# A change to a kernel

A Trainium2 kernel in raw Bass. Each change is traced through the code before it is run; then its result is given, and at the end why.

## The inputs

From the reference program:

~~~python
D_MODEL = 1024
BATCH = 1
SEQ = 256
DEPTH = 2
HEAD_DIM = 64
NSA_HEADS = 8
NSA_GROUPS = 2
NSA_HPG = NSA_HEADS // NSA_GROUPS
CMP_LEN = 32
CMP_STRIDE = 16
CMP_HIDDEN = 256
SEL_BLK = 64
N_SEL = 16
WINDOW = 512
DSA_HEADS = 8
DSA_KV_RANK = 128
IDX_HEADS = 8
IDX_DIM = 64
DSA_TOPK = 256
DIFF_HEADS = 8
DIFF_DIM = 64
D_FF = 4 * D_MODEL
NUM_BUCKETS = 32
MAX_DISTANCE = 128
REL_HEADS = NSA_HEADS + DSA_HEADS
QBLK = 128
N_EVEN = (DEPTH + 1) // 2
N_ODD = DEPTH // 2
ALPHA = (2 * DEPTH) ** 0.25
BETA = (8 * DEPTH) ** -0.25
NEG_INF = -1e30
BIG = 1e9
EPS = 1e-5
NSA_Q = NSA_HEADS * HEAD_DIM
NSA_KV = 2 * NSA_GROUPS * HEAD_DIM
NSA_GATE = NSA_HEADS * 3
DSA_Q = DSA_HEADS * HEAD_DIM
EVEN_SIZES = (NSA_Q, NSA_KV, NSA_KV, NSA_KV, NSA_GATE, DSA_Q, DSA_KV_RANK, IDX_HEADS * IDX_DIM, IDX_DIM, IDX_HEADS)
EVEN_IN = sum(EVEN_SIZES)
EVEN_OUT = NSA_Q + DSA_HEADS * HEAD_DIM
ODD_IN = 3 * DIFF_HEADS * 2 * DIFF_DIM
ODD_OUT = DIFF_HEADS * 2 * DIFF_DIM
DEPTH_2 = 1
CONV_W = 5
def setup_inputs(seed=0):
    out = dict(first_inputs(seed))
    for name, value in second_inputs(seed + 1).items():
        if name != "x":
            out[name + "_2"] = value
    return out
def setup_inputs(seed=0):
    import zlib
    import numpy as np
    out = dict(_drawn_inputs(seed))
    spreads = {}
    factors = {'nsa_pe_k': 19.988,
     'dsa_kv_norm': 8.0,
     'diff_subln': 8.0,
     'dn_out_norm_2': 11.687,
     'q_norm_2': 27.356,
     'k_norm_2': 27.284,
     'norm_mix_post_2': 3.6,
     'norm_mlp_pre_2': 13.642,
     'norm_mlp_post_2': 51.804}
    for name, (base, spread) in spreads.items():
        noise = np.random.default_rng([zlib.crc32(name.encode()), seed]).standard_normal(out[name].shape)
        drawn = base * np.exp(spread * noise) if base else spread * noise
        out[name] = __import__('jax').numpy.asarray(drawn.astype(out[name].dtype))
    for name, factor in factors.items():
        out[name] = (out[name] * factor).astype(out[name].dtype)
    return out
~~~

## The kernel

This version passes the check below. Parts that the changes do not touch are left out, as marked.

~~~python
import math
from contextlib import ExitStack
from functools import partial
import numpy as np
import concourse.bass as bass
from concourse import mybir
F32 = mybir.dt.float32
F32R = mybir.dt.float32r
ALU = mybir.AluOpType
ACT = mybir.ActivationFunctionType
AX_X = mybir.AxisListType.X
ROOTS = "natural_log_exp_and_others"
P = 128
D = 1024
KT = D // P
SEQ = 256
QT = SEQ // P
# ... lines 18 to 44 left out
def tok(t):
    return slice(t * P, (t + 1) * P)
def half_cols(half):
    return slice(half * 512, (half + 1) * 512)
# ... lines 49 to 57 left out
    at = np.where(dist >= 0, t5_bucket(dist), NUM_BUCKETS)
# ... lines 59 to 88 left out
        np.eye(P, dtype=np.float32), turn(inputs["c"]), turn(inputs["ada_b"]), turn(inputs["ln_g"]),
# ... lines 90 to 92 left out
class Signal:
    def __init__(self, nc, ctx, engine):
        self.nc, self.ctx, self.engine = nc, ctx, engine
# ... lines 96 to 104 left out
    def up(self, *name):
        self.counts[self.on] += 1
        if name:
            self.also(*name)
        return self.sems[self.on], 1
    def also(self, *name):
        here = (self.sems[self.on], self.counts[self.on])
        assert self.counting or self.told[name][1] == here[1], name
        self.told[name] = here
    def at(self, *name):
        return self.told.get(name, (None, 1)) if self.counting else self.told[name]
    def now(self):
        return self.sems[self.on], self.counts[self.on]
# ... lines 118 to 122 left out
    def up(self, name):
        if name not in self.sems:
            self.sems[name] = self.ctx.enter_context(self.nc.semaphore(f"in_{name}"))
        self.counts[name] = self.counts.get(name, 0) + 1
        return self.sems[name], 16
    def at(self, name, times=1):
        return self.sems.get(name), 16 * times
# ... lines 130 to 136 left out
    def take(self, e, name, signal, *told, hold=False):
        i = self.free.pop(0)
        if self.emptied[i] is not None:
            of, what = self.emptied[i]
            e.wait_ge(*of.at(*what))
        self.emptied[i] = (signal, told)
        self.by_name[name] = i
        if not hold:
            self.free.append(i)
        return self.t[i]
# ... lines 147 to 150 left out
    def of(self, name):
        return self.t[self.by_name.get(name, 0)]
# ... lines 153 to 158 left out
        self.at, self.top = 0, 0
    def take(self, name, *shape, rows=P, dtype=F32, at=None):
        n = int(np.prod(shape))
        if at is None:
            at, self.at = self.at, self.at + -(-n // 8) * 8
        assert self.base + 4 * (at + n) <= self.end, (name, at, n, (self.end - self.base) // 4)
        self.top = max(self.top, at + n)
        t = self.nc.alloc_sbuf_tensor_at(name, [P, n], dtype, offset=self.base + 4 * at)
        a = t[0:rows, :]
        if len(shape) == 2:
            return a.rearrange("p (a b) -> p a b", a=shape[0])
        if len(shape) == 3:
            return a.rearrange("p (a b c) -> p a b c", a=shape[0], b=shape[1])
        return a
# ... lines 173 to 207 left out
    name, layer, kind, at, n = piece
# ... lines 209 to 212 left out
def program(nc, I, out):
    ctx = ExitStack()
    with ctx:
        mem = Memory(nc)
        pe, act, vec, pool = (Signal(nc, ctx, n) for n in ("tensor", "scalar", "vector", "gpsimd"))
        landed = Landed(nc, ctx)
        ps = Banks(nc, ctx)
        cols_t = mem.take("cols", N_COLS)
        ident = cols_t[:, 0:P]
        ones = mem.take("ones", P)
        eps5 = mem.take("eps5", 1)
        eps6 = mem.take("eps6", 1)
# ... lines 225 to 236 left out
        x_tok = mem.take("x_tok", QT, D)
# ... lines 238 to 256 left out
        bias = mem.take("bias", 16, SEQ)
# ... lines 258 to 311 left out
        after = late_at + (6 + 2 * LEVELS) * P
# ... lines 313 to 321 left out
        MLP2 = OUT2 + 4
# ... lines 323 to 410 left out
        def rsqrt(e, dst, src, scale, eps, *told):
            n = src.shape[0]
            e.activation(dst, src, ACT.Ln, bias=eps[0:n, 0:1], scale=scale).then_inc(*act.up())
            e.wait_ge(*act.now())
            e.activation(dst, dst, ACT.Exp, scale=-0.5).then_inc(*act.up(*told))
# ... lines 416 to 452 left out
        def ada_put(e, l, j):
# ... lines 454 to 460 left out
            else:
                which = {0: 0, 1: 1, 3: 2, 4: 3}[part]
# ... lines 463 to 605 left out
        def pair_copy(e, dst, name, i0, scale=1.0):
# ... lines 607 to 626 left out
        def ev_scalar(e):
# ... lines 628 to 632 left out
            for k in range(4):
                e.activation(hT[:, k, :], hT[:, k, :], ACT.Identity, bias=mod_cols[:, 1, k:k + 1],
                             scale=mod_cols[:, 0, k:k + 1]).then_inc(*act.up())
# ... lines 636 to 654 left out
            e.activation(iw, ps.of("iw")[:, 0:16].rearrange("p (t n) -> p t n", t=QT), ACT.Copy,
                         scale=8 ** -0.5 * 64 ** -0.5).then_inc(*act.up("iw"))
# ... lines 657 to 715 left out
        def ev_vector(e):
# ... lines 717 to 736 left out
            e.wait_ge(*landed.at("xT"))
# ... lines 738 to 747 left out
            e.wait_ge(*landed.at("kvn"))
# ... lines 749 to 766 left out
            for j in range(8):
# ... lines 768 to 770 left out
                for t, c in PARTS:
# ... lines 772 to 774 left out
                    else:
                        e.wait_ge(*vec.at("isc", j - 1, t))
                        e.scalar_tensor_tensor(isc[:, c], r_, iw[:, t, j:j + 1], isc[:, c], ALU.mult, ALU.add).then_inc(
# ... lines 778 to 792 left out
            e.tensor_scalar(gates, gates, 1.0, None, ALU.add).then_inc(*vec.up())
# ... lines 794 to 803 left out
            for par in range(2):
                e.wait_ge(*pe.at("cmp", par))
                e.scalar_tensor_tensor(pc[:, par::2, 0:NCMP], ps.of(("cmp", par))[:, 0:SEQ].rearrange("p (a n) -> p a n", n=32)[:, :, 0:NCMP],
                                       1.0, bc[:, par::2, :], ALU.mult, ALU.add).then_inc(*vec.up("cmp", par))
# ... lines 808 to 815 left out
            e.tensor_reduce(cst[:, 1, :], z, AX_X, ALU.add).then_inc(*vec.up())
# ... lines 817 to 826 left out
        def compress_gpsimd(e, kv):
# ... lines 828 to 831 left out
            e.tensor_scalar(g_, g_, 0.044715, 1.0, ALU.mult, ALU.add).then_inc(*pool.up())
# ... lines 833 to 836 left out
        def ev_gpsimd(e):
# ... lines 838 to 852 left out
            e.wait_ge(*landed.at("bias", 2))
            e.tensor_copy(bc[:, 0:8, 0:first], bias[:, 0:8, P + CMP_LEN - 1::CMP_STRIDE]).then_inc(*pool.up())
            e.tensor_copy(bc[:, 8:16, :], bias[:, 0:8, CMP_LEN - 1::CMP_STRIDE][:, :, 0:NCMP]).then_inc(*pool.up("bc"))
# ... lines 856 to 870 left out
        def unit_logits_vector(e, u, bias0, bias1, slot_free):
# ... lines 872 to 875 left out
            e.tensor_tensor_reduce(z[:, 0:P], b[:, 0:P], bias0, -1.0, -REPLACED, ALU.add, ALU.min, st[:, 0:1]).then_inc(*vec.up())
            e.tensor_tensor_reduce(z[:, P:UC], b[:, P:UC], bias1, -1.0, -REPLACED, ALU.add, ALU.min, st[:, 1:2]).then_inc(
# ... lines 878 to 914 left out
        def out_multiply(e, tag, c, src, t, first, last):
            w_ = weights(c)
            for kk, (h_, l_) in enumerate(src):
                for half in range(2):
                    cs = half_cols(half)
                    m = split_mm(e, ps.of((tag, t, half))[:, :], (h_[:, tok(t)], l_[:, tok(t)]),
                                 (w_[0][:, kk, cs], w_[1][:, kk, cs]), first and kk == 0, last and kk == KW - 1)
                    if last and kk == KW - 1 and half == 0:
                        m.then_inc(*pe.up("out_half", tag, t))
# ... lines 924 to 929 left out
        def out_tail(e, tag, cs, srcs, second=None):
            for t in range(QT):
                if t == 0:
                    e.wait_ge(*low_made(cs[0]))
                out_multiply(e, tag, cs[0], srcs[0], t, False, False).then_inc(*pe.up("tail", tag, t))
                if t == QT - 1:
                    pe.also("used", cs[0])
                if t == 0:
                    e.wait_ge(*low_made(cs[1]))
                    if second:
                        e.wait_ge(*second)
                out_multiply(e, tag, cs[1], srcs[1], t, False, True).then_inc(*pe.up("out", tag, t))
# ... lines 942 to 979 left out
        def attention_tensor(e):
# ... lines 981 to 1017 left out
            for step in range(2, 8 + 4):
# ... lines 1019 to 1036 left out
                if h >= 0:
                    pair = ("heads", 4 + h // 2)
                    if h % 2 == 0:
                        ps.take(e, pair, vec, "o", "dsa", 4 + h // 2, hold=True)
                        if h == 0:
                            e.wait_ge(*landed.at("w_uv"))
# ... lines 1043 to 1051 left out
        def attention_scalar(e):
            def turn_copy(u):
                unit_turn_scalar(e, u, slot_free(u, pe, "values"))
            for d in range(8):
# ... lines 1056 to 1064 left out
                if d >= 1:
                    if d < 3:
                        e.wait_ge(*pe.at("product", "dq1", d - 1))
                        e.activation(dqT[:, d + 1, :], ps.of(("dq1", d - 1))[:, 0:SEQ], ACT.Copy, scale=SCALE).then_inc(
# ... lines 1069 to 1109 left out
        def attention_vector(e):
# ... lines 1111 to 1123 left out
            def mask_bias(h):
                if h < 8:
                    if h >= 2:
                        e.wait_ge(*vec.at("z", DSA0 + h - 2))
                    e.tensor_tensor(dbias[:, h % 2, 0:P], bias[:, 8 + h, P:SEQ], taken[:, 0:P], ALU.add).then_inc(
# ... lines 1129 to 1181 left out
        def attention_gpsimd(e):
            def mask_bias(h):
                e.tensor_tensor(dbias[:, h % 2, P:UC], bias[:, 8 + h, :], taken[:, P:UC], ALU.add).then_inc(
# ... lines 1185 to 1195 left out
        def features_tensor(e, tag, t, src, by, rows=P, ready=None):
            for i in range(2):
                b = ps.take(e, ("T", tag, t, i), by[i], "h_put", tag, t, i)
                e.wait_ge(*(ready or (act, vec)[i]).at("normed", tag, t))
                for k in range(4):
                    m = e.transpose(b[:, k * P:k * P + rows], src[:, (4 * i + k) * P:(4 * i + k + 1) * P], ident[0:rows, 0:rows])
                m.then_inc(*pe.up("T", tag, t, i))
        def feature_puts(e, by, tag, t, i, dst, at, scale, shift, rows):
            e.wait_ge(*pe.at("T", tag, t, i))
            for k in range(4):
                kk = 4 * i + k
                src, o = ps.of(("T", tag, t, i))[:, k * P:k * P + rows], dst[:, kk, at:at + rows]
                if by is act:
                    if shift is None:
                        c = e.activation(o, src, ACT.Copy, scale=scale[:, kk:kk + 1])
                    else:
                        c = e.activation(o, src, ACT.Identity, bias=shift[:, kk:kk + 1], scale=scale[:, kk:kk + 1])
                elif shift is None:
                    c = e.tensor_scalar(o, src, scale[:, kk:kk + 1], None, ALU.mult)
                else:
                    c = e.tensor_scalar(o, src, scale[:, kk:kk + 1], shift[:, kk:kk + 1], ALU.mult, ALU.add)
                c.then_inc(*(by.up("h_put", tag, t, i) if k == 3 else by.up()))
        def feature_group(i, at, rows):
            return slice(None), slice(4 * i, 4 * i + 4), slice(at, at + rows)
        def feature_high(e, by, tag, t, i, dst, halves_, at, rows=P):
            grp = feature_group(i, at, rows)
            e.wait_ge(*by.at("h_put", tag, t, i))
            e.activation(halves_[0][grp], dst[grp], ACT.Copy).then_inc(*act.up("h_high", tag, t, i))
        def feature_low(e, tag, t, i, dst, halves_, at, rows=P):
# ... lines 1225 to 1228 left out
        PUTS = ((act, act), (act, vec))
# ... lines 1230 to 1239 left out
        def norm_scalar(e, tag, c0):
            g, b = mod_cols[:, 0, :], mod_cols[:, 1, :]
            for t in range(QT):
# ... lines 1243 to 1246 left out
                e.activation(n_tok[:, t, 0:512], y_tmp[:, t, 0:512], ACT.Identity, scale=rstd, bias=shift).then_inc(
# ... lines 1248 to 1258 left out
        def residual_vector(e, tag, sub, t, x_ready):
            y, st = y_tmp[:, t, :], stats[:, t, :]
            for half in range(2):
                cs = half_cols(half)
                e.wait_ge(*pe.at("out" if half else "out_half", tag, t))
                e.tensor_tensor(y[:, cs], ps.of((tag, t, half))[:, :], gate_rows[:, sub, cs], ALU.mult).then_inc(
# ... lines 1265 to 1270 left out
            e.scalar_tensor_tensor(y, x_tok[:, t, :], ALPHA, y, ALU.mult, ALU.add).then_inc(*vec.up())
            e.wait_ge(*vec.now())
            e.bn_stats(st[:, 0:6], y[:, 0:512]).then_inc(*vec.up())
            e.bn_stats(st[:, 6:12], y[:, 512:D]).then_inc(*vec.up())
            e.wait_ge(*vec.now())
            e.bn_aggr(st[:, 12:14], st[:, 0:12]).then_inc(*vec.up("var", tag, t))
        def norm_vector(e, tag, sub, x_ready, c0):
            for t in range(QT):
# ... lines 1279 to 1284 left out
                e.tensor_scalar(n_tok[:, t, 512:D], y[:, 512:D], rstd, shift, ALU.mult, ALU.add).then_inc(
# ... lines 1286 to 1292 left out
        def new_residual(e, tag, ln_uses, t):
            x_, n_ = x_tok[:, t, :], n_tok[:, t, :]
            if t == 0:
                e.wait_ge(*landed.at("ln_rows", 2 * ln_uses))
                e.wait_ge(*act.at("normed", tag, QT - 1))
            e.tensor_tensor(x_, n_, ln_rows[:, 0, :], ALU.mult).then_inc(*vec.up())
            e.wait_ge(*vec.now())
            e.tensor_tensor(x_, x_, ln_rows[:, 1, :], ALU.add).then_inc(*vec.up("x", tag, t))
# ... lines 1301 to 1331 left out
        def mlp_scalar(e, tag, base, tmp, beside={}):
            end = len(WEIGHTS)
            round_weights(e, base + 2)
            for step in range(N_UP + LAG):
                if step < N_UP:
                    r_, grp = tmp[:, step % 2, :], u_group(step)
                    round_weights(e, up_at(base, step) + 3)
                    e.wait_ge(*pe.at("up", tag, step))
                    if step >= 2:
                        e.wait_ge(*vec.at("u", tag, step - 2))
                    e.activation(r_, ps.of(("up", tag, step))[:, :], ACT.Relu).then_inc(*act.up("relu", tag, step))
                    e.wait_ge(*act.now())
                    e.activation(r_, r_, ACT.Square).then_inc(*act.up())
                    if step >= US:
                        e.wait_ge(*pe.at("down", tag, step - US))
                    e.wait_ge(*act.now())
                    e.activation(uH[grp], r_.rearrange("p (a b) -> p a b", a=KW), ACT.Copy).then_inc(*act.up("u", tag, step))
                if 0 <= step - LAG < N_UP - 2 and down_at(base, step - LAG) + 3 < end:
                    round_weights(e, down_at(base, step - LAG) + 3)
                if step in beside:
                    beside[step](e)
# ... lines 1353 to 1452 left out
        def diff_scalar(e):
            def copy_pair(i, part):
# ... lines 1455 to 1460 left out
                e.activation(dst[:, s:s + 2, :], ps.of(("pair", i, part))[:, :].rearrange("p (a b) -> p a b", a=2),
                             ACT.Copy, scale=SCALE if part == 0 else 1.0).then_inc(*act.up("pair", i, part))
# ... lines 1463 to 1465 left out
            def pair_root(i):
# ... lines 1467 to 1469 left out
                for j in range(4):
                    c = e.activation(o_tok[:, i % 2, tok(j)], ps.of(("o2", i))[:, tok(j)], ACT.Square,
                                     accum_out=o_st[:, i % 2, 0, j:j + 1])
# ... lines 1473 to 1475 left out
            def pair_high(i):
                e.wait_ge(*pe.at("o2T", i))
                e.activation(oH[:, 2 * i:2 * i + 2, :], ps.of(("o2T", i))[:, :].rearrange("p (a b) -> p a b", a=2),
                             ACT.Copy, scale=subln[:, 0:1]).then_inc(*act.up("o2_high", i))
            e.wait_ge(*vec.at("lam_before"))
            e.activation(lam_c[:, 0:2], lam_c[:, 0:2], ACT.Exp).then_inc(*act.up("lam"))
# ... lines 1482 to 1512 left out
        def diff_vector(e):
# ... lines 1514 to 1529 left out
            e.wait_ge(*landed.at("lam"))
            e.tensor_tensor(lam_p.rearrange("p (a d) -> p a d", a=2), l4[:, :, 0, :], l4[:, :, 1, :], ALU.mult).then_inc(*vec.up())
            e.wait_ge(*vec.now())
            e.tensor_reduce(lam_c[:, 0:2], lam_p.rearrange("p (a d) -> p a d", a=2), AX_X, ALU.add).then_inc(
# ... lines 1534 to 1538 left out
            e.tensor_scalar(lam_c[:, 2:3], lam_c[:, 2:3], -LAMBDA_INIT, None, ALU.add).then_inc(*vec.up("lam"))
# ... lines 1540 to 1577 left out
        mem.at = after_cols
# ... lines 1579 to 1595 left out
        mem.at = two_at
# ... lines 1597 to 1613 left out
        mem.at = phase_base + 4640
# ... lines 1615 to 1628 left out
        mem.at = after_cols
        n_end = mem.take("n_end", QT, D)
        h_end = mem.take("h_end", KT, SEQ)
        post_mlp = mem.take("post_mlp", D)
        st3 = mem.take("st3", QT, 16)
        relu_end = mem.take("relu_end", 2, 512)
        post_mix = mem.take("post_mix", D, at=after + 336)
        post = (post_mix, post_mlp)
# ... lines 1637 to 1644 left out
        def meta_norm_scalar(e):
            e.wait_ge(*landed.at("late", LATE))
            e.activation(meta_n, meta_x, ACT.Square, accum_out=rms[0:META, 0, 2:3]).then_inc(*act.up())
# ... lines 1648 to 1650 left out
            e.activation(meta_n, meta_x, ACT.Copy, scale=rms[0:META, 1, 2:3]).then_inc(*act.up("normed", "b2", 2))
# ... lines 1652 to 1661 left out
        def two_norms_scalar(e):
            for t in range(QT):
# ... lines 1664 to 1667 left out
                e.activation(n_tok[:, t, :], x_tok[:, t, :], ACT.Square, accum_out=rms[:, 0, t:t + 1]).then_inc(*act.up())
# ... lines 1669 to 1671 left out
                e.activation(n_tok[:, t, 0:512], x_tok[:, t, 0:512], ACT.Copy, scale=rms[:, 1, t:t + 1]).then_inc(
# ... lines 1673 to 1682 left out
        def two_norms_vector(e):
            for t in range(QT):
# ... lines 1685 to 1688 left out
                if t == 0:
                    e.wait_ge(*landed.at("ln_rows", 8))
# ... lines 1691 to 1693 left out
                e.scalar_tensor_tensor(x_tok[:, t, :], y, rstd, ln_rows[:, 1, :], ALU.mult, ALU.add).then_inc(*vec.up("x", "m1", t))
                e.wait_ge(*act.at("rms", t))
                e.tensor_scalar(n_tok[:, t, 512:D], x_tok[:, t, 512:D], rms[:, 1, t:t + 1], None, ALU.mult).then_inc(
# ... lines 1697 to 1722 left out
        def rows_tensor(e, kv):
            for t in (2, 0, 1):
# ... lines 1725 to 1727 left out
                for h in range(4):
                    m = e.transpose(b[0:r, tok(h)], cT[:, 4 + 4 * kv + h, rows_of(t)], ident)
# ... lines 1730 to 1736 left out
        def in_tensor(e, axial):
# ... lines 1738 to 1740 left out
            for t in range(QT):
                keep_running(e, IDLE["b2"][t], "b2", t)
                features_tensor(e, "b2", t, n_tok[:, t, :], PUTS[t])
# ... lines 1744 to 1763 left out
            pe.also("used", IN2 + 6)
# ... lines 1765 to 1773 left out
        def norm_logs(e, g4):
            for i in range(4 * g4, 4 * g4 + 4):
                e.wait_ge(*pe.at("sums", i))
                e.activation(conv[:, i, 0:L2], ps.of(("sums", i))[:, 0:L2], ACT.Ln, bias=eps6[:, 0:1]).then_inc(*act.up("ln", i))
            grp = slice(4 * g4, 4 * g4 + 4)
            e.wait_ge(*act.now())
            e.activation(conv[:, grp, 0:L2], conv[:, grp, 0:L2], ACT.Exp, scale=-0.5).then_inc(*act.up("rsqrt", g4))
        def in_scalar(e, axial):
# ... lines 1782 to 1808 left out
            e.activation(ex_row, a_log_row, ACT.Exp).then_inc(*act.up("a_log"))
            e.wait_ge(*vec.at("b_max"))
            e.activation(st2[:, :, 8:16], st2[:, :, 8:16], ACT.Exp, scale=-1.0).then_inc(*act.up("b_exp"))
            e.wait_ge(*vec.at("g_abs"))
            e.activation(st2[:, :, 16:24], st2[:, :, 16:24], ACT.Exp, scale=-1.0).then_inc(*act.up())
            e.wait_ge(*act.now())
            e.activation(st2[:, :, 16:24], st2[:, :, 16:24], ACT.Ln, bias=ones[:, 0:1]).then_inc(*act.up("g_ln"))
# ... lines 1816 to 1833 left out
        def in_vector(e, axial):
            def taps(g4):
# ... lines 1836 to 1842 left out
                for j in range(1, 5):
                    for i in group:
                        e.wait_ge(*vec.at("tap", i, j - 1))
                        e.scalar_tensor_tensor(cT[:, i, :], conv[:, i, j:j + L2], tap(i, j), cT[:, i, :], ALU.mult, ALU.add).then_inc(
# ... lines 1847 to 1862 left out
            for g4 in (1, 0):
                grp = slice(4 * g4, 4 * g4 + 4)
                e.wait_ge(*act.at("rsqrt", g4))
# ... lines 1866 to 1874 left out
            e.tensor_tensor(g_, g_, dtb_row.unsqueeze(1).broadcast_to([P, 3, 8]), ALU.add).then_inc(*vec.up())
# ... lines 1876 to 1880 left out
            e.tensor_scalar(tmp, tmp, 1.0, None, ALU.add).then_inc(*vec.up())
# ... lines 1882 to 1884 left out
            e.scalar_tensor_tensor(g_, g_, 0.0, tmp2, ALU.max, ALU.add).then_inc(*vec.up())
# ... lines 1886 to 1913 left out
        def by_half(b, rows, n, at=0, groups=4):
# ... lines 1915 to 1921 left out
        before = {(0, 0): (0, 2), (0, 1): (0, 0), (1, 1): (1, 2), (1, 0): (1, 1)}
        def delta_tensor(e, d, t, first):
# ... lines 1924 to 1935 left out
            if t == 2:
                e.wait_ge(*landed.at("late", LATE))
# ... lines 1938 to 1959 left out
            for h, o in enumerate(four(b)):
                m = e.transpose(o, B["a"][0:C, h, 0:C], ident[0:C, 0:C])
# ... lines 1962 to 2009 left out
            for h in range(4):
                o = b[0:C, tok(h)]
# ... lines 2012 to 2016 left out
            if real:
# ... lines 2018 to 2021 left out
                for h in range(4):
                    e.matmul(b[:, tok(h)], B["qdec"][:, h, :], S[:, h, :], start=True, stop=False)
                    m = e.matmul(b[:, tok(h)], B["qk"][:, h, :], B["bek"][:, h, :], start=False, stop=True)
# ... lines 2025 to 2031 left out
            for h in range(4):
                m = e.matmul(b[:, tok(h)], B["kdec"][0:C, h, :], B["bek"][0:C, h, :], start=True, stop=True)
            m.then_inc(*pe.up("s", k))
            yield
        def delta_scalar(e, d, t, first):
# ... lines 2037 to 2044 left out
            def scaled_rows(name, kv, scale, *told):
                for h in range(4):
                    e.activation(B[name][0:C, h, :], kv_tok[0:C, t, kv, tok(h)], ACT.Copy, scale=scale[0:C, h:h + 1]).then_inc(
# ... lines 2048 to 2051 left out
            e.activation(e_last, b[:, 4:8], ACT.Exp).then_inc(*act.up())
# ... lines 2053 to 2055 left out
            e.activation(e_tot[0:C], e_tot[0:C], ACT.Exp).then_inc(*act.up())
            e.activation(e_gc[0:C], gc[0:C], ACT.Exp).then_inc(*act.up("e_gc", k))
            yield
            e.wait_ge(*vec.at("R", k))
            if real:
                e.activation(B["qdec"], ps.of(("R", k))[:, :].rearrange("p (h c) -> p h c", h=4), ACT.Exp).then_inc(*act.up())
            e.activation(v_("a"), v_("a"), ACT.Exp, scale=-1.0).then_inc(*act.up("a", k))
# ... lines 2063 to 2068 left out
            if real:
                e.activation(B["qk"], B["qk"], ACT.Exp).then_inc(*act.up("qk", k))
# ... lines 2071 to 2085 left out
            if real:
                e.wait_ge(*pe.at("nw", k))
                e.activation(B["x"], by_head(ps.of(("nw", k)), P), ACT.Copy, scale=-1.0).then_inc(*act.up("nw", k))
# ... lines 2089 to 2095 left out
        def delta_vector(e, d, t, first):
# ... lines 2097 to 2118 left out
            vec.also("R", k)
# ... lines 2120 to 2126 left out
            vec.also("a", k)
# ... lines 2128 to 2138 left out
            vec.also("x0", k)
# ... lines 2140 to 2142 left out
            vec.also("xT", k, 0)
            yield
            for l in range(1, n_levels):
# ... lines 2146 to 2158 left out
                elif l == JOIN - 1:
# ... lines 2160 to 2162 left out
                    vec.also("xT", k, l)
# ... lines 2164 to 2166 left out
                else:
                    e.tensor_tensor(xs, xs, by_half(b, slice(0, C), N, 0, 8), ALU.subtract).then_inc(*vec.up("x", k, l))
                    vec.also("xT", k, l)
# ... lines 2170 to 2176 left out
            if real:
# ... lines 2178 to 2181 left out
                else:
                    e.tensor_tensor(o_acc[:, t, :], o_acc[:, t, :], b, ALU.add).then_inc(*vec.up("o_acc", k))
# ... lines 2184 to 2186 left out
            if real:
                for h in range(4):
                    e.scalar_tensor_tensor(S[:, h, :], S[:, h, :], e_last[:, h:h + 1], b[:, tok(h)], ALU.mult,
                                           ALU.add).then_inc(*vec.up())
                vec.also("s", k)
# ... lines 2192 to 2213 left out
        def axial_tensor(e):
            for t in range(3):
# ... lines 2216 to 2220 left out
                if t < 2:
# ... lines 2222 to 2225 left out
                    for i in range(4):
                        m = e.transpose(b[:, tok(i)], rot[:, 2 * i:2 * i + 2, :].rearrange("p a b -> p (a b)"), ident)
# ... lines 2228 to 2230 left out
                e.transpose(b[:, 0:r], rot[0:r, 8:10, :].rearrange("p a b -> p (a b)"), ident[0:r, 0:r]).then_inc(*pe.up("akT", t))
                yield
            for step in range(len(AXIAL) + 2):
                u = step - 2
                if u >= 0:
# ... lines 2236 to 2241 left out
                    for kt in range(3):
                        r = TT_ROWS[kt]
                        for i, lo in enumerate(HALVES):
                            m = e.matmul(o[lo, tok(t)], av[0:r, kt, HALVES[g]], paT[u % 2][0:r, i, tok(kt)], start=kt == 0, stop=kt == 2)
                    m.then_inc(*pe.up("avalues", u))
                    if t == 1:
                        pe.also("heads2", pair)
# ... lines 2249 to 2251 left out
                if 0 <= u < len(AXIAL):
                    for i in range(2):
# ... lines 2254 to 2256 left out
                        e.transpose(b[:, 0:P], z[:, 0:P], ident)
                        e.transpose(b[:, P:2 * P], z[:, P:2 * P], ident)
                        e.transpose(b[0:META, 2 * P:3 * P], z[:, SEQ:L2], ident).then_inc(*pe.up("aturn", u, i))
                    yield
                u = step
                if u < len(AXIAL):
# ... lines 2263 to 2267 left out
                    for i, lo in enumerate(HALVES):
                        e.matmul(ps.of(("alogits", u, i))[:, 0:L2], aT[lo, pair, tok(t)], akT[lo, pair // 2, :],
                                 start=True, stop=True).then_inc(*pe.up("alogits", u, i))
                    yield
        def axial_scalar(e):
            for t in range(3):
# ... lines 2274 to 2276 left out
                e.activation(sqk[0:r, h0:10, :], aqk[0:r, t, h0:10, :], ACT.Square).then_inc(*act.up("rot_square", t))
                yield
                e.wait_ge(*vec.at("rot_sum", t))
                rsqrt(e, rst[0:r, 1, h0:10], rst[0:r, 0, h0:10], 1.0 / 64, eps6, "rot_root", t)
# ... lines 2281 to 2283 left out
                if t < 2:
                    e.wait_ge(*pe.at("aT", t))
                    e.activation(aT[:, :, tok(t)], ps.of(("aT", t))[:, :].rearrange("p (a b) -> p a b", a=4), ACT.Copy).then_inc(
# ... lines 2287 to 2293 left out
            for step in range(len(AXIAL) + 2):
# ... lines 2295 to 2311 left out
                if u < len(AXIAL):
# ... lines 2313 to 2317 left out
                    for i in range(2):
                        h = 2 * pair + i
                        e.activation(z[:, i, :], ps.of(("alogits", u, i))[:, 0:L2], ACT.Exp, bias=st[:, i, 0:1],
                                     scale=q_scale[:, t, h:h + 1], accum_out=st[:, i, 1:2]).then_inc(*act.up("ae", u, i))
                    for i in range(2):
                        e.wait_ge(*vec.at("arecip", u, i))
                        e.activation(z[:, i, :], z[:, i, :], ACT.Copy, scale=st[:, i, 2:3]).then_inc(*act.up("ap", u, i))
                    yield
        def rotate_vector(e, t):
# ... lines 2327 to 2331 left out
            e.tensor_reduce(rst[0:r, 0, h0:10], sq_, AX_X, ALU.add).then_inc(*vec.up("rot_sum", t))
# ... lines 2333 to 2360 left out
            e.tensor_tensor(o_hi, o_hi, tmp2, ALU.add).then_inc(*vec.up("rot", t))
# ... lines 2362 to 2390 left out
        def end_tensor(e):
            out_begin(e, "y2")
            for n, i in enumerate((2, 3)):
                e.wait_ge(*vec.at("o", "axial", 2 * i + 1))
                out_step(e, "y2", OUT2 + n, heads_of(i), n == 0)
            for t in range(QT):
                b = ps.take(e, ("dn", t), vec, "dn", t)
                e.wait_ge(*vec.at("dn_gated", t))
                for h in range(4):
                    m = e.transpose(b[:, tok(h)], o_acc[:, t, tok(h)], ident)
                m.then_inc(*pe.up("dn", t))
            e.wait_ge(*vec.at("dn", 0))
            e.wait_ge(*vec.at("dn", 1))
            out_tail(e, "y2", (OUT2 + 2, OUT2 + 3), (heads_of(0), heads_of(1)))
            for t in range(QT):
                for half in range(2):
# ... lines 2407 to 2413 stand in the diff
                    e.wait_ge(*vec.at("h", "y2", t, i))
            mlp_tensor(e, "m2", MLP2, {})
        def dn_group(t):
            return slice(None), slice(0, 4), tok(t)
        def post_norm_scalar(e, tag, t):
# ... lines 2419 to 2429 stand in the diff
                e.wait_ge(*vec.at("dn_sum", t))
                rsqrt(e, st2[:, t, 4:8], st2[:, t, 0:4], 1.0 / P, eps6, "dn_root", t)
            round_weights(e, OUT2 + 2)
            for t in range(QT):
                e.wait_ge(*pe.at("dn", t))
                e.activation(oH[dn_group(t)], ps.of(("dn", t))[:, :].rearrange("p (a b) -> p a b", a=4), ACT.Copy,
                             scale=col("dn_norm")).then_inc(*act.up("dn_high", t))
# ... lines 2437 to 2474 stand in the diff
                s0, s1 = st2[:, t, 0:4], st2[:, t, 4:8]
                e.wait_ge(*vec.now())
                e.tensor_tensor(osq, o4, o4, ALU.mult).then_inc(*vec.up())
                e.wait_ge(*vec.now())
                e.tensor_reduce(s0, osq, AX_X, ALU.add).then_inc(*vec.up("dn_sum", t))
                e.wait_ge(*act.at("dn_root", t))
                e.tensor_tensor(o4, o4, s1.unsqueeze(2).broadcast_to([P, 4, P]), ALU.mult).then_inc(*vec.up())
                e.wait_ge(*vec.now())
                e.tensor_tensor(o_acc[:, t, :], o_acc[:, t, :], z_tok[:, t, :], ALU.mult).then_inc(*vec.up("dn_gated", t))
            lower_weights(e, OUT2 + 2)
            for t in range(QT):
                e.wait_ge(*act.at("dn_high", t))
                e.scalar_tensor_tensor(oL[dn_group(t)], ps.of(("dn", t))[:, :].rearrange("p (a b) -> p a b", a=4), col("dn_norm"),
                                       oH[dn_group(t)].bitcast(F32), ALU.mult, ALU.subtract).then_inc(*vec.up("dn", t))
# ... lines 2489 to 2498 stand in the diff
            for i in range(2):
                feature_low(e, "y2", 1, i, h_end, x_split, P)
            lower_weights(e, MLP2 + 1)
            mlp_vector(e, "m2", MLP2, relu_end, {})
            for t in range(QT):
                post_norm_vector(e, "m2", 1, t)
        def tensor(e):
            pe.stage("ev")
            ev_tensor(e)
            attention_tensor(e)
            norm_tensor(e, "y0")
            pe.stage("mlp0")
            for t in range(QT):
                for i in range(2):
# ... lines 2513 to 2530 left out
        def scalar(e):
# ... lines 2532 to 2537 left out
            mlp_scalar(e, "m0", MLP0, relu_tmp)
# ... lines 2539 to 2545 left out
            mlp_scalar(e, "m1", MLP1, relu_tmp, {12: meta_norm_scalar, 14: meta_puts_scalar, 16: meta_high_scalar})
# ... lines 2547 to 2557 left out
        def vector(e):
# ... lines 2559 to 2561 left out
            norm_vector(e, "y0", 0, landed.at("x_tok", QT), MLP0)
# ... lines 2563 to 2593 left out
        def row_loads(e, ln):
# ... lines 2595 to 2598 left out
            for i, name in enumerate(("ln_g", "ln_b")):
                e.dma_start(ln_rows[:, i, :], I[name][ln // 2, ln % 2].partition_broadcast(P)).then_inc(*landed.up("ln_rows"))
        def early_loads(e):
            e.dma_start(hT, I["xT"][:, :, :]).then_inc(*landed.up("xT"))
            e.dma_start(kvn_row, I["dsa_kv_norm"][0].partition_broadcast(P)).then_inc(*landed.up("kvn"))
        def mixer_loads(e):
            e.dma_start(bias, I["bias_by_distance"][:, :, :]).then_inc(*landed.up("bias"))
            e.dma_start(ukT, I["ukT"][:, :, :]).then_inc(*landed.up("bias"))
            e.dma_start(w_uv, I["dsa_w_uv"][0].rearrange("r h d -> r (h d)")).then_inc(*landed.up("w_uv"))
            e.dma_start(lam, I["diff_lam"][0].rearrange("a d -> (a d)").partition_broadcast(P)).then_inc(*landed.up("lam"))
        def residual_load(e):
            for t in range(QT):
                e.dma_start(x_tok[:, t, :], I["x"][0, tok(t), :]).then_inc(*landed.up("x_tok"))
        def late_loads(e):
            e.wait_ge(*pe.at("out", "y1", QT - 1))
            e.dma_start(all_masks, I["square_masks"][:, :]).then_inc(*landed.up("late"))
            e.dma_start(a_log_row, I["a_log_2"][0].rearrange("a b -> (a b)").partition_broadcast(P)).then_inc(*landed.up("late"))
            e.dma_start(dtb_row, I["dt_bias_2"][0].rearrange("a b -> (a b)").partition_broadcast(P)).then_inc(*landed.up("late"))
            e.dma_start(qk_norm_row[:, 0, :], I["q_norm_2"][0].partition_broadcast(P)).then_inc(*landed.up("late"))
            e.dma_start(qk_norm_row[:, 1, :], I["k_norm_2"][0].partition_broadcast(P)).then_inc(*landed.up("late"))
            e.dma_start(meta_x, I["meta_tokens_2"][:, :]).then_inc(*landed.up("late"))
            for t in range(3):
                r = TT_ROWS[t]
                e.dma_start(rope[0:r, t, :], I["rope_tables"][t * P:t * P + r, :]).then_inc(*landed.up("late"))
        def post_mix_load(e):
            for d in range(2):
                e.wait_ge(*pe.at("s", (d, 2)))
            e.dma_start(post_mix, I["norm_mix_post_2"][0].partition_broadcast(P)).then_inc(*landed.up("post"))
        def post_mlp_load(e):
            e.wait_ge(*vec.at("dn", 1))
            e.dma_start(post_mlp, I["norm_mlp_post_2"][0].partition_broadcast(P)).then_inc(*landed.up("post"))
        BESIDE = {6: early_loads, RING_AT["ada", 0, 4, 0]: lambda e: gate_load(e, 0, 0), RING_AT["w", 3]: mixer_loads,
                  RING_AT["w", 6]: residual_load, RING_AT["w", 8]: lambda e: gate_load(e, 0, 1),
                  RING_AT["w", MLP0 + 4]: lambda e: row_loads(e, 0), RING_AT["w", OD + 4]: lambda e: row_loads(e, 1),
                  RING_AT["ada", 1, 4, 0]: lambda e: gate_load(e, 1, 0), RING_AT["ada", 1, 10, 0]: lambda e: gate_load(e, 1, 1),
                  RING_AT["w", OD + 8]: lambda e: row_loads(e, 2), RING_AT["w", MLP1 + 24]: lambda e: row_loads(e, 3),
                  RING_AT["w", MLP1 + 8]: late_loads, RING_AT["w", OUT2 + 2]: post_mix_load,
                  RING_AT["w", MLP2 + 4]: post_mlp_load}
        DELTA_ENDS = {("w", OUT2 + 2): lambda: pe.at("xT", (0, 1), LEVELS - 1), ("w", OUT2 + 3): lambda: pe.at("xT", (1, 0), LEVELS - 1),
                      ("w", MLP2): lambda: pe.at("o", (0, 1)), ("w", MLP2 + 1): lambda: pe.at("o", (1, 0))}
        def sync(e):
            e.dma_start(cols_t, I["columns"][:, :]).then_inc(*landed.up("cols"))
            for k, item in enumerate(LOADS):
                if k in BESIDE:
                    BESIDE[k](e)
                if k >= SLOTS:
                    e.wait_ge(*ring_free(LOADS[k - SLOTS]))
                if item in DELTA_ENDS:
# ... lines 2647 to 2655 stand in the diff
            counts.counting = False
        for counts in (pe, act, vec, pool, landed, ps):
            counts.again()
        block = ctx.enter_context(nc.Block())
        block.tensor(tensor)
        block.scalar(scalar)
        block.vector(vector)
        block.gpsimd(gpsimd)
        block.sync(sync)
INPUTS = [
    "x", "ada_b", "ln_g", "ln_b", "dsa_kv_norm", "dsa_w_uv", "diff_lam", "meta_tokens_2", "a_log_2", "dt_bias_2",
    "q_norm_2", "k_norm_2", "norm_mix_post_2", "norm_mlp_post_2",
]
def prepare(inputs):
# ... lines 2670 to 2672 left out
    arrays["xT"] = np.ascontiguousarray(np.asarray(inputs["x"])[0].T.reshape(KT, P, SEQ).transpose(1, 0, 2))
# ... lines 2674 to 2686 left out
def kernel(**inputs):
# ... lines 2688 to 2693 left out
    out = nc.dram_tensor("out", (1, SEQ, D), F32, kind="ExternalOutput").ap()
# ... lines 2695 to 2697 left out
~~~

## The check

Each version is built for the chip and then run in the instruction-level simulator with its race detector on. The run must end, and the outputs must be finite and agree with the reference within bounds. A version can fail by a data race, a semaphore race, a deadlock, NaN or inf, wrong values, a read of memory that it has not written, or a refusal by the build. The simulator fills memory that was never written with NaN and refuses most reads of bytes that still belong to an earlier tile.

## Change 1, to the kernel above

~~~diff
--- before.py
+++ after.py
@@ -2407,7 +2407,12 @@
                     ps.give(("y2", t, half))
             for t in range(QT):
                 keep_running(e, IDLE["y2"][t], "y2", t)
-                features_tensor(e, "y2", t, n_end[:, t, :], PUTS[t])
+                for i in range(2):
+                    b = ps.take(e, ("T", "y2", t, i), PUTS[t][i], "h_put", "y2", t, i)
+                    e.wait_ge(*vec.at("post", "y2", t, i))
+                    for k in range(4):
+                        m = e.transpose(b[:, tok(k)], x_tok[:, t, (4 * i + k) * P:(4 * i + k + 1) * P], ident)
+                    m.then_inc(*pe.up("T", "y2", t, i))
             keep_running(e, IDLE["y2"][QT], "y2", QT)
             for t in range(QT):
                 for i in range(2):
@@ -2419,11 +2424,28 @@
             st = st3[:, t, :]
             for half in range(2):
                 e.wait_ge(*pe.at("out" if half else "out_half", tag, t))
-                c = e.activation(n_end[:, t, half_cols(half)], ps.of((tag, t, half))[:, :], ACT.Square,
-                                 accum_out=st[:, half:half + 1])
+                c = e.activation(relu_end[:, half, :], ps.of((tag, t, half))[:, :], ACT.Square, accum_out=st[:, half:half + 1])
                 c.then_inc(*(act.up("post_sq", tag, t) if half else act.up()))
             e.wait_ge(*vec.at("post_sum", tag, t))
-            rsqrt(e, st[:, 3:4], st[:, 2:3], 1.0 / D, eps6, "post_root", tag, t)
+            scale = 1.0 / D if tag == "y2" else st[:, 11:12]
+            e.activation(st[:, 3:4], st[:, 2:3], ACT.Ln, bias=eps6[:, 0:1], scale=scale).then_inc(*act.up())
+            e.wait_ge(*act.now())
+            if tag == "y2":
+                e.activation(st[:, 3:4], st[:, 3:4], ACT.Exp, scale=-0.5).then_inc(*act.up("post_root", tag, t))
+            else:
+                e.activation(st[:, 3:4], st[:, 3:4], ACT.Exp, scale=-0.5, bias=st[:, 10:11]).then_inc(*act.up("post_root", tag, t))
+        def mlp_length_scalar(e):
+            for t in range(QT):
+                st = st3[:, t, :]
+                e.wait_ge(*vec.at("post", "y2", t, 1))
+                e.activation(n_end[:, t, :], x_tok[:, t, :], ACT.Square, accum_out=st[:, 8:9]).then_inc(*act.up())
+                e.wait_ge(*act.now())
+                e.activation(st[:, 9:10], st[:, 8:9], ACT.Ln, bias=eps6[:, 0:1], scale=1.0 / D).then_inc(*act.up())
+                e.wait_ge(*act.now())
+                e.activation(st[:, 10:11], st[:, 9:10], ACT.Copy, scale=-1.0).then_inc(*act.up())
+                e.activation(st[:, 11:12], st[:, 9:10], ACT.Exp, scale=-2.0).then_inc(*act.up())
+                e.wait_ge(*act.now())
+                e.activation(st[:, 11:12], st[:, 11:12], ACT.Copy, scale=1.0 / D).then_inc(*act.up("mlp_length", t))
         def end_scalar(e):
             mlp_pre = col("mlp_pre", 0, KT)
             for t in range(QT):
@@ -2437,38 +2459,38 @@
             round_weights(e, OUT2 + 3)
             round_weights(e, MLP2)
             for t in range(QT):
-                st = st3[:, t, 8:16]
                 post_norm_scalar(e, "y2", t)
-                if t:
-                    for i in range(2):
-                        feature_puts(e, act, "y2", 0, i, h_end, 0, mlp_pre, None, P)
-                e.wait_ge(*vec.at("post", "y2", t))
-                e.activation(n_end[:, t, :], x_tok[:, t, :], ACT.Square, accum_out=st[:, 0:1]).then_inc(*act.up())
-                e.wait_ge(*act.now())
-                rsqrt(e, st[:, 2:3], st[:, 0:1], 1.0 / D, eps6, "mlp_rms", t)
-                e.wait_ge(*act.now())
-                e.activation(n_end[:, t, 0:512], x_tok[:, t, 0:512], ACT.Copy, scale=st[:, 2:3]).then_inc(*act.up("normed", "y2", t))
+            for i in range(2):
+                feature_puts(e, act, "y2", 0, i, h_end, 0, mlp_pre, None, P)
             for i in range(2):
                 feature_high(e, act, "y2", 0, i, h_end, x_split, 0)
             feature_puts(e, act, "y2", 1, 0, h_end, P, mlp_pre, None, P)
             for i in range(2):
                 feature_high(e, PUTS[1][i], "y2", 1, i, h_end, x_split, P)
             round_weights(e, MLP2 + 1)
-            mlp_scalar(e, "m2", MLP2, relu_end)
+            mlp_scalar(e, "m2", MLP2, relu_end, {4: mlp_length_scalar})
             for t in range(QT):
                 post_norm_scalar(e, "m2", t)
         def post_norm_vector(e, tag, which, t):
             st = st3[:, t, :]
-            e.wait_ge(*act.at("post_sq", tag, t))
-            e.tensor_scalar(st[:, 2:3], st[:, 0:1], st[:, 1:2], None, ALU.add).then_inc(*vec.up("post_sum", tag, t))
-            e.wait_ge(*act.at("post_root", tag, t))
             e.wait_ge(*landed.at("post", which + 1))
             for half in range(2):
                 cs = half_cols(half)
-                e.scalar_tensor_tensor(n_end[:, t, cs], ps.of((tag, t, half))[:, :], st[:, 3:4], post[which][:, cs],
-                                       ALU.mult, ALU.mult).then_inc(*vec.up("y", tag, t, half))
-            e.wait_ge(*vec.now())
-            e.tensor_tensor(x_tok[:, t, :], x_tok[:, t, :], n_end[:, t, :], ALU.add).then_inc(*vec.up("post", tag, t))
+                e.wait_ge(*pe.at("out" if half else "out_half", tag, t))
+                if tag == "m2":
+                    e.wait_ge(*act.at("mlp_length", t))
+                e.tensor_tensor(n_end[:, t, cs], ps.of((tag, t, half))[:, :], post[which][:, cs], ALU.mult).then_inc(
+                    *vec.up("gained", tag, t, half))
+            e.wait_ge(*act.at("post_sq", tag, t))
+            e.tensor_scalar(st[:, 2:3], st[:, 0:1], st[:, 1:2], None, ALU.add).then_inc(*vec.up("post_sum", tag, t))
+            for half in range(2):
+                vec.also("y", tag, t, half)
+            e.wait_ge(*act.at("post_root", tag, t))
+            for half in range(2):
+                cs = half_cols(half)
+                e.wait_ge(*vec.at("gained", tag, t, half))
+                e.scalar_tensor_tensor(x_tok[:, t, cs], n_end[:, t, cs], st[:, 3:4], x_tok[:, t, cs], ALU.mult, ALU.add).then_inc(
+                    *vec.up("post", tag, t, half))
         def end_vector(e):
             for t in range(QT):
                 o4 = o_acc[:, t, :].rearrange("p (h c) -> p h c", h=4)
@@ -2489,10 +2511,7 @@
             lower_weights(e, OUT2 + 3)
             lower_weights(e, MLP2)
             for t in range(QT):
-                st = st3[:, t, 8:16]
                 post_norm_vector(e, "y2", 0, t)
-                e.wait_ge(*act.at("mlp_rms", t))
-                e.tensor_scalar(n_end[:, t, 512:], x_tok[:, t, 512:], st[:, 2:3], None, ALU.mult).then_inc(*vec.up("normed", "y2", t))
             for i in range(2):
                 feature_low(e, "y2", 0, i, h_end, x_split, 0)
             feature_puts(e, vec, "y2", 1, 1, h_end, P, col("mlp_pre", 0, KT), None, P)
@@ -2647,9 +2666,11 @@
                     e.wait_ge(*DELTA_ENDS[item]())
                 e.dma_start(ring_part(item), source(item)).then_inc(*landed.up(f"ring{k % SLOTS}"))
             for t in range(QT):
-                e.wait_ge(*vec.at("post", "m2", t))
-                e.dma_start(out[0, tok(t), :], x_tok[:, t, :]).then_inc(*landed.up("stored"))
-            e.wait_ge(*landed.at("stored", QT))
+                for half in range(2):
+                    cs = half_cols(half)
+                    e.wait_ge(*vec.at("post", "m2", t, half))
+                    e.dma_start(out[0, tok(t), cs], x_tok[:, t, cs]).then_inc(*landed.up("stored"))
+            e.wait_ge(*landed.at("stored", 2 * QT))
         for engine in (tensor, scalar, vector, gpsimd, sync):
             engine(Counting())
         for counts in (pe, act, vec, pool):
~~~

### Trace

1. The hunks in order.
- Hunk 1 (`end_tensor`): `features_tensor` over `n_end` becomes an inline loop that transposes `x_tok[:, t, ...]` into banks `("T","y2",t,i)`. It waits on `vec.at("post","y2",t,i)`.
- Hunk 2 (`post_norm_scalar`): the Square's dummy output moves from `n_end` to `relu_end[:, half, :]`. The root takes `st[:, 11:12]` as scale and `st[:, 10:11]` as bias for "m2". The new `mlp_length_scalar` writes `n_end` and `st3` columns 8 to 11 and signals `"mlp_length"`.
- Hunk 3 (`end_scalar`): the pre-MLP norm is removed, the t=0 puts move after the loop, and `mlp_length_scalar` runs beside step 4.
- Hunk 3 too (`post_norm_vector`): a new first step multiplies bank `(tag, t, half)` by `post[which]` into `n_end`. `"y"` is now attached to the `post_sum` add, and `"post"` is signalled per half.
- Hunk 4 (`end_vector`): the `"mlp_rms"` wait and the `"normed"` write go.
- Hunk 5 (`sync`): four half-row stores, with a final wait for `2 * QT`.

2. Signal names. Is a removed name still awaited? `"normed","y2"` was awaited in `features_tensor`, and that call is replaced. `"mlp_rms"` loses both its producer and its waiter. The three printed waits on `"post"` (hunks 1, 2 and 5) all carry the half index. `"y"` is still defined for both halves. No dangling name appears in the printed code.

3. Transposes in hunk 1. For t=0, i=0 the columns are 0 to 511, written by the `scalar_tensor_tensor` that signals `("post","y2",0,0)`. For t=1, i=1 the columns are 512 to 1023, covered by `("post","y2",1,1)`. `tok(k)` equals the old `k*P:k*P+rows` with rows 128. `x_tok` is fp32 in SBUF, which is a legal operand. These reads are ordered.

4. Who reads bank `("y2", t, half)`, before the change? ScalarE waited on `pe.at("out_half"/"out")` and read the bank with `ACT.Square`. VectorE read it only after `act.at("post_sq")` and `act.at("post_root")`. Both ScalarE reads had therefore completed before VectorE touched either bank.

5. The same banks after the change, for t=0.
- ScalarE: `e.wait_ge(*pe.at("out" if half else "out_half", tag, t))`, then `e.activation(relu_end[:, half, :], ps.of((tag, t, half))[:, :], ACT.Square, ...)`.
- VectorE: `e.wait_ge(*landed.at("post", which + 1))`, then the same `pe.at("out" if half else "out_half", tag, t)` wait, then `e.tensor_tensor(n_end[:, t, cs], ps.of((tag, t, half))[:, :], post[which][:, cs], ALU.mult)`.
- The wait on `act.at("post_sq", tag, t)` now stands after both multiplies.

Does any earlier wait of VectorE order it against the Square? Its last printed ScalarE waits are on `"dn_high"`. The `lower_weights` calls that follow are printed, but their body is left out. They precede the loop, and their ScalarE counterparts `round_weights(e, OUT2 + 3)` and `round_weights(e, MLP2)` precede the Square in `end_scalar`. In the other direction, ScalarE waits on VectorE only at `"post_sum"`, after both Squares. So both engines are released by the same TensorE increment and read all 128 partitions and all 512 columns of one bank, with no semaphore between them.

6. Is read against read a fault? The Trainium skill, "PSUM — Partial Sum Buffer", states that two different engines on one bank and quadrant at once raise `PSUM_COLLISION`. It says this includes a ScalarE read with a VectorE read, and that colliding readers mostly get wrong data. The pair in step 5 is such a conflict. It recurs for half 1 after `("out","y2",0)`. It recurs for t=1 too, where VectorE's last wait is `("post_root","y2",0)`, which precedes ScalarE's t=1 Squares. For "m2" the added wait on `"mlp_length"` points to step 4 of the MLP and orders nothing at its end. All eight bank reads of the two tags are unordered pairs.

7. The dummy output `relu_end[:, half, :]`. At t=1 the Square rewrites what t=0 wrote, and between them stand the `post_sum` wait and `act.now()`, so that is ordered. For "m2", VectorE's use of `relu_end` lies in `mlp_vector`, which is left out. Offsets from `after_cols`: `n_end` 2048 words, `h_end` 2048, `post_mlp` 1024, `st3` 32, then `relu_end` at 5152 to 6176. `relu_end` is now first written earlier than before. Which earlier tensors share those bytes is in lines left out, so this point stays open.

8. Bank release through `"y"`. `vec.also("y", ...)` records the count of the `post_sum` add. That add waited on `"post_sq"` and follows both multiplies on VectorE's counter, so reaching that count covers the readers on both engines. The `ps.take` in hunk 1 may reuse the bank safely after it.

9. `mlp_length_scalar`.
- It waits on `("post","y2",t,1)`, a count that includes half 0, before reading `x_tok` and overwriting `n_end`.
- Columns 8, 9, 10 and 11 are each written before they are read, with `act.now()` between dependent instructions.
- VectorE's "m2" write of `n_end` waits on `"mlp_length"`, and its later write of `x_tok` follows that.
- A deadlock would need `"post"` to depend on MLP step 4, and it does not.

10. Arithmetic. With r = (mean x² + eps)^-0.5, the relu² MLP output scales by r². The normed result is y·r²·(r⁴·mean y² + eps)^-0.5. Column 9 holds L = −2 ln r, so column 10 is ln r² and column 11 is r⁴/D. These match the scale and bias used. The values would agree, apart from rounding on unnormalised inputs.

11. Stores. Four DMAs raise `"stored"` by 16 each, and `landed.at("stored", 2 * QT)` is 64, the full count. Each store waits on its own half's `"post"`.

12. Weighing. No space is added and no operand looks illegal, so the build should go through. The signals, the arithmetic and the stores close. The earlier write to `relu_end` is only a possible fault, and it would arise at the same instruction. The unordered ScalarE and VectorE reads of bank `("y2", 0, 0)` exist on every schedule and come first among the certain faults. The forecast is a failure as a data race, by PSUM bank conflict, at the first post-norm of the last mixer.

Verdict before the run: it fails with a data race (chance of passing: 17 in 100).

### Result

The version failed with a data race.

~~~text
PsumBankConflict: PSUM bank conflict (core 0): Activation READ(bank6) and the earlier DVE READ(bank6) both use PSUM bank 6, partitions 0-31, and nothing orders them: the earlier instruction is DVE instruction #1200 and engine Activation is only synchronized with DVE instructions through #1198.
Prior Instruction I-12476 : DVE TensorTensor wait:S[tensor_end]>=6 out=[dt.float32@n_end_210_set:[[2048, 128], [1, 512]]] in=[dt.float32@bank6_set:[[512, 128], [1, 512]], dt.float32@post_mix_215_set:[[1024, 128], [1, 512]]] op=AluOpType.mult  update:S[vector_end]++1
Current Instruction I-9968 : ACT Activation wait:S[tensor_end]>=6 out=[dt.float32@relu_end_214_set:[[1024, 128], [1, 512]], dt.float32@st3_213_set:[[32, 128], [1, 1]]] in=[dt.float32@bank6_set:[[512, 128], [1, 512]], 0, 1, 0] func=ActivationFunctionType.Square  update:S[scalar_end]++1
~~~

## Trying a fix

Steps 5 and 6 found this: DVE I-12476, multiplying by `post_mix`, and Activation Square I-9968 both read bank6 behind only `tensor_end>=6`; Activation knows DVE through #1198, not #1200. A repair must order each half's multiply after its Square; half 0 lacks a named signal.

~~~diff
--- before.py
+++ after.py
@@ -2426,5 +2426,5 @@
                 e.wait_ge(*pe.at("out" if half else "out_half", tag, t))
                 c = e.activation(relu_end[:, half, :], ps.of((tag, t, half))[:, :], ACT.Square, accum_out=st[:, half:half + 1])
-                c.then_inc(*(act.up("post_sq", tag, t) if half else act.up()))
+                c.then_inc(*act.up("post_sq" if half else "post_sq_half", tag, t))
             e.wait_ge(*vec.at("post_sum", tag, t))
             scale = 1.0 / D if tag == "y2" else st[:, 11:12]
@@ -2480,4 +2480,5 @@
                 if tag == "m2":
                     e.wait_ge(*act.at("mlp_length", t))
+                e.wait_ge(*act.at("post_sq" if half else "post_sq_half", tag, t))
                 e.tensor_tensor(n_end[:, t, cs], ps.of((tag, t, half))[:, :], post[which][:, cs], ALU.mult).then_inc(
                     *vec.up("gained", tag, t, half))
~~~

Each multiply now follows the Square of its own bank, for both tags and both values of `t`. Increment totals are unchanged, and both Squares precede the `post_sum` wait, so no cycle arises. The multiply by `post` still comes before the root. The remaining risk is the earlier write to `relu_end`, whose bytes may belong to a tensor in left-out lines, and the numerical bounds. A pass is more likely than not. Chance of passing: 77 in 100.

The patched version passed the check.

The run confirms the fix in the simulator; the patched version was not run on a chip. The patch cures the fault: each multiply follows the Square of its own half, in both tags. It gives up only the overlap of those two reads of one bank. The later `"post_sq"` wait and the kept TensorE and `"mlp_length"` waits are now redundant. The forecast's doubts about `relu_end` and the bounds did not come true. The fix said that a repair must put each multiply after its Square, which is too strict: a Square that waits for its half's multiply would order the two reads as well (not tried).

## Why change 1 failed

The rule is that two engines may not access one PSUM bank and quadrant unordered, reads included. It comes from the Trainium skill, "PSUM — Partial Sum Buffer", and the message agrees. Before the change, VectorE's reads of these banks stood behind its waits on `"post_sq"` and `"post_root"`; the change moved them ahead of both. By that page a chip is harmed too when the reads overlap: status 1004 and mostly wrong data read (not run).

The trace in hindsight. Step 5 decided it, and step 6 supplied the rule; both hold. Step 5 rested partly on the left-out `lower_weights`, and step 7 on `mlp_vector` and the left-out layout. The open doubt of step 7 is settled for the simulator: the patched version keeps the Square's write to `relu_end[:, half, :]` and passes, so it was no fault there. That version also keeps the arithmetic of step 10 and the stores of step 11. The message confirms one "y2" pair; the other seven pairs of step 6 are not reported, and the per-half wait orders all eight.

To carry over. When a change moves a VectorE read of a PSUM bank ahead of its wait on ScalarE, check whether both engines now read that bank behind the same TensorE signal alone. Any two accesses by different engines to one bank and quadrant, read against read included, need an order made by semaphore waits, either directly between the two engines or through a third.
